# A change to a kernel

A Trainium2 kernel in Tile. Each change is traced through the code before it is run; then its result is given, and at the end why.

## The reference

~~~python
import jax, jax.numpy as jnp
from jax import lax
import numpy as np
D_MODEL = 1024
BATCH = 1
SEQ = 1024
DEPTH = 2
CTX_LEN = 256
GRID_W = 64
HEAD_DIM = 64
AXIS_DIM = HEAD_DIM // 2
ATTN_WIDTH = D_MODEL // 2
N_Q_HEADS = ATTN_WIDTH // HEAD_DIM
N_KV_HEADS = N_Q_HEADS // 4
KV_WIDTH = N_KV_HEADS * HEAD_DIM
FOURIER_WIDTH = D_MODEL // 4
FOURIER_GROUP = 64
N_FOURIER_GROUPS = FOURIER_WIDTH // FOURIER_GROUP
GMLP_WIDTH = D_MODEL // 4
GMLP_HEAD = 64
N_GMLP_HEADS = GMLP_WIDTH // GMLP_HEAD
CHUNK = 128
Q_BLOCK = 128
MIX_WIDTH = ATTN_WIDTH + FOURIER_WIDTH + GMLP_WIDTH
IN_WIDTH = ATTN_WIDTH + 2 * KV_WIDTH + FOURIER_WIDTH + 2 * GMLP_WIDTH
SPLITS = [ATTN_WIDTH, ATTN_WIDTH + KV_WIDTH, ATTN_WIDTH + 2 * KV_WIDTH,
          ATTN_WIDTH + 2 * KV_WIDTH + FOURIER_WIDTH,
          ATTN_WIDTH + 2 * KV_WIDTH + FOURIER_WIDTH + GMLP_WIDTH]
D_FF = 4 * D_MODEL
ROPE_THETA = 10000.0
EPS = 1e-6
kernel_name = 'hybrid_fourier_gmlp_gqa_prefix_dit'
def rms_norm(x, g):
    xf = x.astype(jnp.float32)
    y = xf * lax.rsqrt(jnp.mean(xf * xf, axis=-1, keepdims=True) + EPS)
    return (y * g.astype(jnp.float32)).astype(x.dtype)
def modulate(h, shift, scale):
    return h * (1 + scale) + shift
def adaln(cond, w, b):
    return jnp.split(jax.nn.silu(cond) @ w + b, 6, axis=-1)
def axial_rope_tables(n, dtype):
    rows = n // GRID_W
    row = jnp.repeat(jnp.arange(rows, dtype=jnp.float32), GRID_W)
    col = jnp.tile(jnp.arange(GRID_W, dtype=jnp.float32), rows)
    inv = ROPE_THETA ** (-jnp.arange(0, AXIS_DIM, 2, dtype=jnp.float32) / AXIS_DIM)
    ar = (row[:, None] * inv)[:, None, :]
    ac = (col[:, None] * inv)[:, None, :]
    return tuple(t.astype(dtype) for t in (jnp.cos(ar), jnp.sin(ar), jnp.cos(ac), jnp.sin(ac)))
def rope_1d(x, cos, sin):
    x1, x2 = jnp.split(x, 2, axis=-1)
    return jnp.concatenate([x1 * cos - x2 * sin, x1 * sin + x2 * cos], axis=-1)
def apply_axial_rope(x, tabs):
    cr, sr, cc, sc = tabs
    xr, xc = jnp.split(x, 2, axis=-1)
    return jnp.concatenate([rope_1d(xr, cr, sr), rope_1d(xc, cc, sc)], axis=-1)
def heads(t, h):
    return t.reshape(t.shape[0], t.shape[1], h, HEAD_DIM)
def attend(q, k, v):
    s = jnp.einsum('bqkgd,btkd->bkgqt', q, k).astype(jnp.float32) * (HEAD_DIM ** -0.5)
    p = jax.nn.softmax(s, axis=-1).astype(v.dtype)
    return jnp.einsum('bkgqt,btkd->bqkgd', p, v)
def latent_attention(q, k, v):
    b, s, hq, d = q.shape
    g = hq // N_KV_HEADS
    nblk = s // Q_BLOCK
    qb = q.reshape(b, nblk, Q_BLOCK, N_KV_HEADS, g, d).transpose(1, 0, 2, 3, 4, 5)
    out = lax.map(lambda qblk: attend(qblk, k, v), qb)
    return out.transpose(1, 0, 2, 3, 4, 5).reshape(b, s, hq * d)
def context_attention(q, k, v):
    b, n, hq, d = q.shape
    g = hq // N_KV_HEADS
    return attend(q.reshape(b, n, N_KV_HEADS, g, d), k, v).reshape(b, n, hq * d)
def fourier_mix(f):
    b, n, _ = f.shape
    fg = f.astype(jnp.float32).reshape(b, n, N_FOURIER_GROUPS, FOURIER_GROUP)
    y = jnp.fft.fft2(fg, axes=(1, 3), norm='ortho').real
    return y.reshape(b, n, FOURIER_WIDTH).astype(f.dtype)
def chunk_spatial_gate(u, v, v_g, w_s, b_s):
    b, n, _ = u.shape
    u = jax.nn.gelu(u)
    vh = jax.nn.gelu(v).reshape(b, n // CHUNK, CHUNK, N_GMLP_HEADS, GMLP_HEAD)
    vh = rms_norm(vh, v_g.reshape(N_GMLP_HEADS, GMLP_HEAD))
    sp = jnp.einsum('hpq,bcqhd->bcphd', w_s, vh) + b_s.T[None, None, :, :, None]
    return u * sp.reshape(b, n, GMLP_WIDTH)
def squared_relu_mlp(h, w1, w2):
    return jnp.square(jax.nn.relu(h @ w1)) @ w2
def layer(x, ctx, c, c_ctx, w_ada, b_ada, g1, g2, w_in, q_g, k_g, v_g, w_s, b_s, w_out, w1, w2, update_ctx):
    sh1, sc1, gt1, sh2, sc2, gt2 = [m[:, None, :] for m in adaln(c, w_ada, b_ada)]
    csh1, csc1, cgt1, csh2, csc2, cgt2 = adaln(c_ctx, w_ada, b_ada)
    px = modulate(rms_norm(x, g1), sh1, sc1) @ w_in
    pc = modulate(rms_norm(ctx, g1), csh1, csc1) @ w_in
    qx, kx, vx, fx, ux, gvx = jnp.split(px, SPLITS, axis=-1)
    qc, kc, vc, fc, uc, gvc = jnp.split(pc, SPLITS, axis=-1)
    tabs = axial_rope_tables(x.shape[1], x.dtype)
    qx = apply_axial_rope(rms_norm(heads(qx, N_Q_HEADS), q_g), tabs)
    kx = apply_axial_rope(rms_norm(heads(kx, N_KV_HEADS), k_g), tabs)
    kc = rms_norm(heads(kc, N_KV_HEADS), k_g)
    vx = heads(vx, N_KV_HEADS)
    vc = heads(vc, N_KV_HEADS)
    k_all = jnp.concatenate([kc, kx], axis=1)
    v_all = jnp.concatenate([vc, vx], axis=1)
    mix_x = jnp.concatenate([latent_attention(qx, k_all, v_all),
                             fourier_mix(fx),
                             chunk_spatial_gate(ux, gvx, v_g, w_s, b_s)], axis=-1) @ w_out
    x = x + gt1 * mix_x
    x = x + gt2 * squared_relu_mlp(modulate(rms_norm(x, g2), sh2, sc2), w1, w2)
    if update_ctx:
        qc = rms_norm(heads(qc, N_Q_HEADS), q_g)
        mix_c = jnp.concatenate([context_attention(qc, kc, vc),
                                 fourier_mix(fc),
                                 chunk_spatial_gate(uc, gvc, v_g, w_s, b_s)], axis=-1) @ w_out
        ctx = ctx + cgt1 * mix_c
        ctx = ctx + cgt2 * squared_relu_mlp(modulate(rms_norm(ctx, g2), csh2, csc2), w1, w2)
    return x, ctx
def setup_inputs(seed: int = 0) -> dict:
    key = jax.random.key(seed)
    ks = jax.random.split(key, 17)
    f32 = jnp.float32
    n = lambda k, s: jax.random.normal(k, s, dtype=f32)
    return {
        'x': n(ks[0], (BATCH, SEQ, D_MODEL)),
        'c': n(ks[1], (BATCH, D_MODEL)),
        'ctx': n(ks[2], (BATCH, CTX_LEN, D_MODEL)),
        'c_ctx': n(ks[3], (D_MODEL,)),
        'w_ada': n(ks[4], (DEPTH, D_MODEL, 6 * D_MODEL)) * (0.5 * D_MODEL ** -0.5),
        'b_ada': n(ks[5], (DEPTH, 6 * D_MODEL)) * 0.01,
        'norm1_g': 1.0 + 0.02 * n(ks[6], (DEPTH, D_MODEL)),
        'norm2_g': 1.0 + 0.02 * n(ks[7], (DEPTH, D_MODEL)),
        'w_in': n(ks[8], (DEPTH, D_MODEL, IN_WIDTH)) * D_MODEL ** -0.5,
        'q_norm_g': 1.0 + 0.02 * n(ks[9], (DEPTH, HEAD_DIM)),
        'k_norm_g': 1.0 + 0.02 * n(ks[10], (DEPTH, HEAD_DIM)),
        'gmlp_v_g': 1.0 + 0.02 * n(ks[11], (DEPTH, GMLP_WIDTH)),
        'w_spatial': n(ks[12], (DEPTH, N_GMLP_HEADS, CHUNK, CHUNK)) * CHUNK ** -0.5,
        'b_spatial': n(ks[13], (DEPTH, N_GMLP_HEADS, CHUNK)) * 0.02,
        'w_out': n(ks[14], (DEPTH, MIX_WIDTH, D_MODEL)) * MIX_WIDTH ** -0.5,
        'w_mlp1': n(ks[15], (DEPTH, D_MODEL, D_FF)) * D_MODEL ** -0.5,
        'w_mlp2': n(ks[16], (DEPTH, D_FF, D_MODEL)) * D_FF ** -0.5,
    }
def reference(x, c, ctx, c_ctx, w_ada, b_ada, norm1_g, norm2_g, w_in, q_norm_g, k_norm_g, gmlp_v_g,
              w_spatial, b_spatial, w_out, w_mlp1, w_mlp2):
    for l in range(DEPTH):
        x, ctx = layer(x, ctx, c, c_ctx, w_ada[l], b_ada[l], norm1_g[l], norm2_g[l], w_in[l],
                       q_norm_g[l], k_norm_g[l], gmlp_v_g[l], w_spatial[l], b_spatial[l], w_out[l],
                       w_mlp1[l], w_mlp2[l], l < DEPTH - 1)
    return x
_drawn_inputs = setup_inputs
def setup_inputs(seed=0):
    import zlib
    import numpy as np
    out = dict(_drawn_inputs(seed))
    spreads = {}
    factors = {'ctx': 8.0,
     'c_ctx': 2.922,
     'b_ada': 2.698,
     'norm1_g': 8.0,
     'norm2_g': 4.478,
     'q_norm_g': 8.0,
     'k_norm_g': 8.0,
     'gmlp_v_g': 8.0,
     'b_spatial': 8.0}
    for name, (base, spread) in spreads.items():
        noise = np.random.default_rng([zlib.crc32(name.encode()), seed]).standard_normal(out[name].shape)
        drawn = base * np.exp(spread * noise) if base else spread * noise
        out[name] = __import__('jax').numpy.asarray(drawn.astype(out[name].dtype))
    for name, factor in factors.items():
        out[name] = (out[name] * factor).astype(out[name].dtype)
    return out
~~~

## The kernel

This version passes the check below. Parts that the changes do not touch are left out, as marked.

~~~python
from contextlib import ExitStack
import numpy as np
import concourse.bass as bass
import concourse.tile as tile
from concourse import mybir
from concourse._compat import with_exitstack
from concourse.masks import make_identity
from concourse.tile_scheduler import get_on_chip_tiles_written_by_instruction
F32 = mybir.dt.float32
F32R = mybir.dt.float32r
BF16 = mybir.dt.bfloat16
AF = mybir.ActivationFunctionType
ALU = mybir.AluOpType
AX = mybir.AxisListType
P = 128
D = 1024
KC = D // P
# ... lines 18 to 22 left out
NFF = DFF // P
NP = NFF // 2
POOLT = (1, 3)
FSUM = ((2, 1, 6), (2, 6))
YSUM = (1, 3)
HD = 64
# ... lines 29 to 37 left out
WTAG = ("W1", "W2")
MIX_ORDER = (4, 5, 6, 7, 0, 1, 2, 3)
DEPTH = 2
# ... lines 41 to 49 left out
WG = (0, 1)
# ... lines 51 to 59 left out
QUADS = [(0, 1, 2, 3), (4, 5, 6, 7), (8, 9)]
# ... lines 61 to 63 left out
    for _ in range(2):
# ... lines 65 to 99 left out
def allocate_in_order(tc, first, tag_of):
    seen, last = set(), {}
    for ins in tc.nc.cur_bb.bb.instructions[first:]:
        for t in get_on_chip_tiles_written_by_instruction(ins):
# ... lines 104 to 106 left out
            seen.add(t.name)
            prev = last.get(tag)
            if prev is not None and prev is not ins:
                tc.add_manual_dep(ins, prev.name,
                                  mybir.DependencyInfo(mybir.DependencyClass.NoSync, mybir.DependencyReason.DATA),
                                  reason="slot order")
            last[tag] = ins
@with_exitstack
def hybrid_block_kernel(ctx: ExitStack, tc: tile.TileContext, a: dict, out: bass.AP):
# ... lines 116 to 123 left out
    def alloc(tag, shape, dt):
        cnt[0] += 1
        tag_of[f"{tag}_{cnt[0]}"] = tag
        return sb.tile([P] + list(shape), dt, tag=tag, bufs=BUFS[tag], name=f"{tag}_{cnt[0]}")
    def S(*shape, dt=F32):
        return alloc("S", shape, dt)
    def L(*shape, dt=F32):
        return alloc("L", shape, dt)
    def T(*shape, dt=F32R):
        return alloc("T", shape, dt)
    def M(*shape, dt=F32):
        return alloc("M", shape, dt)
    def R(*shape):
        return alloc("R", shape, F32)
    def small(tag, shape, bufs, dt=F32):
        cnt[0] += 1
        tag_of[f"{tag}_{cnt[0]}"] = tag
        return sb.tile([P] + list(shape), dt, tag=tag, bufs=bufs, name=f"{tag}_{cnt[0]}")
# ... lines 142 to 147 left out
    V, A, E, G = nc.vector, nc.scalar, nc.tensor, nc.gpsimd
    def load(dst, src):
        nc.sync.dma_start(dst, src)
    def store(dst, src):
        nc.sync.dma_start(dst, src)
    def pair(mk, w):
        if 2 * w <= 512:
            t = mk(2, w, dt=F32R)
            return t[:, 0], t[:, 1]
        return mk(w, dt=F32R), mk(w, dt=F32R)
# ... lines 158 to 161 left out
    def mm3(o, lh, ll, rh, rl, first, last):
        E.matmul(o, lh, rh, start=first, stop=False)
        E.matmul(o, lh, rl, start=False, stop=False)
        E.matmul(o, ll, rh, start=False, stop=last)
    bg = []
    bgp = []
    def pump(n=1, q=bg):
        while n > 0 and q:
            try:
                next(q[0])
                n -= 1
            except StopIteration:
                q.pop(0)
    def finish_bg():
        for q in (bgp, bg):
            while q:
                pump(1, q)
    def step(g, n=1):
        for _ in range(n):
            next(g, None)
    def run(g):
        for _ in g:
# ... lines 184 to 189 left out
    G.memset(ones, 1.0)
    cc = M(P)
    load(cc[0:8, :], a["c"].rearrange("o (k p) -> (o k) p", p=P))
    load(cc[8:16, :], a["c_ctx"].rearrange("(k p) -> k p", p=P))
    cps = PB(512)
    E.transpose(cps[:, 0:16], cc[0:16, :], ident[0:16, 0:16])
    sil = small("sil", [16], 1)
    A.activation(sil, cps[:, 0:16], AF.Silu)
    silr = small("silr", [KC, 4], 1, F32R)
    A.copy(silr[:, :, 0:2], sil.rearrange("p (j k) -> p k j", j=2))
    V.tensor_sub(silr[:, :, 2:4], sil.rearrange("p (j k) -> p k j", j=2), silr[:, :, 0:2])
    mods = {}
    gn1, gn2, bcol = {}, {}, {}
    def ada_constants():
        for nm, dct in (("norm1_g", gn1), ("norm2_g", gn2)):
            raw = M(P)
            load(raw[0:16, :], a[nm].rearrange("l (k p) -> (l k) p", p=P))
# ... lines 207 to 212 left out
        raw = M(P)
        load(raw[0:96, :], a["b_ada"].rearrange("l (k p) -> (l k) p", p=P))
# ... lines 215 to 220 left out
    def mod_cols(l, grp, c0, n, cols):
        if (l, grp) not in mods:
            mods[l, grp] = small(f"mod{grp}", [2, KC], 2)
        for j, src in enumerate(cols):
            mt = mods[l, grp][:, j, c0:c0 + n]
            V.tensor_add(mt, src, bcol[l][:, grp * KC + c0:grp * KC + c0 + n])
            if grp in (1, 4):
                gn = gn1[l] if grp == 1 else gn2[l]
                V.scalar_tensor_tensor(mt, mt, 1.0, gn[:, c0:c0 + n], ALU.add, ALU.mult)
    def ada_on_pe(l, groups, quarter):
        ws = []
        for g in groups:
            for half in range(2):
                w = L(4, 256)
                ws.append(w)
                rows = a["w_ada"][l, 4 * half * P:4 * (half + 1) * P, g * D + quarter * 256:g * D + (quarter + 1) * 256]
                load(w, rows.rearrange("(k p) n -> p k n", p=P))
        yield
        parts = []
        for w in ws:
            for k2 in range(2):
                raw = w[:, 2 * k2:2 * k2 + 2, :]
                h, lo = S(2, 256, dt=F32R), S(2, 256, dt=F32R)
                A.copy(h, raw)
                (G if k2 in RAMPG else V).tensor_tensor(lo, raw, h, ALU.subtract)
                parts += [(h[:, kk], lo[:, kk]) for kk in range(2)]
        yield
        pr = PB(2, 256)
        for i, (h, lo) in enumerate(parts):
            gi, k = divmod(i, KC)
            E.matmul(pr[0:4, gi, :], silr[:, k, :], h, start=(k == 0), stop=False)
            E.matmul(pr[0:2, gi, :], silr[:, k, 0:2], lo, start=False, stop=(k == KC - 1))
        yield
        r = M(2, 256)
        A.copy(r[0:4], pr[0:4])
        tp = PB(2, 2, 4)
        for gi, g in enumerate(groups):
            for i in range(2):
                E.transpose(tp[:, gi, i, :], r[0:4, gi, i * P:(i + 1) * P], ident[0:4, 0:4])
            cols = small("acol", [2, 2], 1)
            V.tensor_copy(cols, tp[:, gi, :, 2:4])
# ... lines 262 to 274 stand in the diff
                        V.tensor_scalar_mul(ac[j], w[:, kk, :], s)
                    else:
                        V.scalar_tensor_tensor(ac[j], w[:, kk, :], s, ac[j], ALU.mult, ALU.add)
            yield None
        yield ac
    def ada_cols(l, grp, quarter, ac):
        tp = PB(2, 2)
        for j, x in enumerate(ac):
# ... lines 283 to 292 stand in the diff
                ada_cols(l, *prev)
# ... lines 294 to 299 stand in the diff
    def slow_sums(l, c0, ac, mk_t, mk_w, act):
        n = ac.shape[1]
        for i in range(KC // 2):
            w = mk_w(2, 256)
            load(w, a["w_ada"][l, 2 * i * P:2 * (i + 1) * P, c0:c0 + 256].rearrange("(k p) n -> p k n", p=P))
            for kk in range(2):
                k = 2 * i + kk
                t = ac if k == 0 else mk_t(n, 256)
                if act:
                    for j in range(n):
                        A.activation(t[:, j, :], w[:, kk, :], AF.Copy, scale=sil[:, j * 8 + k:j * 8 + k + 1])
                else:
                    G.tensor_tensor(t, bc(w[:, kk, :].unsqueeze(1), [P, n, 256]),
                                    bc(sil[:, k:k + 8 * (n - 1) + 1:8].unsqueeze(2), [P, n, 256]), ALU.mult)
                if k:
                    G.tensor_tensor(ac, ac, t, ALU.add)
                yield
    def streams(ac):
        return [ac[:, j, :] for j in range(ac.shape[1])]
    def ada_slow(l, units):
        for grp, quarter in units:
            ac = S(2, 256)
            yield from slow_sums(l, grp * D + quarter * 256, ac, S, S, False)
            for _ in range(POOL_LAG):
                yield
            ada_cols(l, grp, quarter, streams(ac))
            yield
    def ada_early(l, units):
        acs = []
        for i, (grp, quarter) in enumerate(units):
# ... lines 330 to 332 left out
            yield from slow_sums(l, grp * D + quarter * 256, acs[-1], lambda *s: T(*s, dt=F32), R, True)
        yield True
        for (grp, quarter), ac in zip(units, acs):
            ada_cols(l, grp, quarter, streams(ac))
            yield
    def gate_row(l, dst):
        for quarter in range(4):
            c0 = 5 * D + quarter * 256
            ac = S(1, 256)
            yield from slow_sums(l, c0, ac, S, S, False)
            for _ in range(POOL_LAG):
                yield
            bias = M(256)
            load(bias, bc(a["b_ada"][l:l + 1, c0:c0 + 256], [P, 256]))
            o = PB(512)
            E.matmul(o[:, 0:256], ones, ac[:, 0, :], start=True, stop=True)
            V.tensor_add(dst[quarter // 2][:, (quarter % 2) * 256:(quarter % 2) * 256 + 256], o[:, 0:256], bias)
            yield
    def rstd_chain(dst, ssq, n, inv_n):
# ... lines 352 to 355 left out
        V.tensor_scalar(v, ssq, inv_n, EPS, ALU.mult, ALU.add)
# ... lines 357 to 359 left out
        V.scalar_tensor_tensor(t, v, -0.5, t, ALU.mult, ALU.mult)
        V.scalar_tensor_tensor(dst, t, 1.5, r, ALU.add, ALU.mult)
    class Rows:
        def __init__(self, qi):
            self.w = len(QUADS[qi]) * P
            self.per = D // self.w
            self.t = []
        def grow(self):
            self.t.append(L(self.per, self.w))
        def chunk(self, k):
            return self.t[k // self.per][:, k % self.per, :]
        def move(self, dram, out):
            if not out:
                self.t = []
            for i in range(KC // self.per):
                d = dram[:, i * D:(i + 1) * D]
                if out:
                    store(d, flat(self.t[i]))
                else:
                    self.grow()
                    load(flat(self.t[i]), d)
        def row(self, dram, i):
# ... lines 382 to 384 left out
            load(flat(self.t[i]), dram[:, i * D:(i + 1) * D])
    def spread(rs, n, w):
        rw = M(4, P)
# ... lines 388 to 393 left out
    def scaled(x, rb, am, bm, j, y, pool):
        w = x.w
        for k in range(KC):
            t = M(512)
            V.scalar_tensor_tensor(t[:, :w], x.chunk(k), am[:, j, k:k + 1], rb[:, :w], ALU.mult, ALU.mult)
            h, lo = pair(S, w)
            A.activation(h, t[:, :w], AF.Identity, bias=bm[:, j, k:k + 1])
            if pool and k % 2:
                A.activation(t[:, :w], t[:, :w], AF.Identity, bias=bm[:, j, k:k + 1])
                G.tensor_tensor(lo, t[:, :w], h, ALU.subtract)
            else:
                V.scalar_tensor_tensor(lo, t[:, :w], bm[:, j, k:k + 1], h, ALU.add, ALU.subtract)
            y[0].append(h)
            y[1].append(lo)
            yield
    def square_sum(acc, x, k):
# ... lines 410 to 412 left out
        else:
            sq = M(512)
            A.activation(sq[:, :w], x.chunk(k), AF.Square)
            G.tensor_tensor(acc[:, :w], acc[:, :w], sq[:, :w], ALU.add)
    def norm(x, acc, mod, j, y, pool=False):
# ... lines 418 to 422 left out
        rstd_chain(rs[:, :n], cs[:, :n], n, 1.0 / D)
# ... lines 424 to 426 left out
    def row_stats(x, acc, res):
# ... lines 428 to 432 left out
        rstd_chain(rs[:, :n], cs[:, :n], n, 1.0 / D)
# ... lines 434 to 437 left out
    def keep(l, qi, x):
        xdram[l, qi] = DR(f"x_{l}_{qi}", P, KC * x.w)
        x.move(xdram[l, qi], True)
    def norm_tokens(qi, y):
# ... lines 442 to 445 left out
        for i, t in enumerate(q):
            xt = R(D) if qi == 2 else L(D)
            load(xt, a["x"][0, t * P:(t + 1) * P, :] if t < NT else a["ctx"][0, (t - NT) * P:(t - NT + 1) * P, :])
            toks.append(xt)
        for i in range(n):
            junk = M(D, dt=BF16)
# ... lines 452 to 454 left out
        for i in range(KC // x.per):
# ... lines 456 to 474 left out
    def split_cols(mk, src, c0, w, stage=R):
        for k2 in range(KC // 2):
            raw = stage(2, w)
            load(raw, src[2 * k2 * P:(2 * k2 + 2) * P, c0:c0 + w].rearrange("(k p) n -> p k n", p=P))
            for kk in range(2):
                h, lo = mk(w)
# ... lines 481 to 485 left out
    def k_pair(two=("W1", "W2")):
        tags = iter([two[0]] * 4 + [two[1]] * 4)
        def mk(w):
            tag = next(tags)
            return alloc(tag, [w], F32R), alloc(tag, [w], F32R)
# ... lines 491 to 496 left out
        V.reduce_sum(ssq, sq3, axis=AX.X)
# ... lines 498 to 501 left out
    def split_raw(raw, tag, sub=None):
        hs, ls = [], []
        for half in range(2):
# ... lines 505 to 507 left out
            lo = alloc(tag, [512], F32R)
# ... lines 509 to 512 left out
    def layer(l, ys, norms, bank):
        last = l == DEPTH - 1
# ... lines 515 to 582 left out
        for pi in range(5):
            ts = (2 * pi, 2 * pi + 1)
            w = 512 if ts[0] in tiles else 256
            if l == 0 and pi == 0:
                jobs = [(PB(512), t) for t in QUADS[0]]
                it = proj(jobs, wk, w)
# ... lines 589 to 611 left out
            else:
                wk += list(wk_gen)
                jobs = [(PB(512), t) for t in ts]
# ... lines 615 to 675 left out
        def gmlp_in(qi):
# ... lines 677 to 684 left out
            for i in range(0, n, at_once):
                jobs = [(PB(512), t) for t in q[i:i + at_once]]
# ... lines 687 to 691 left out
        def gmlp_norm(qi):
# ... lines 693 to 707 left out
            for j in range(2):
                h, lo = S(2, 4, HD, dt=F32R), S(2, 4, HD, dt=F32R)
# ... lines 710 to 741 left out
        def fourier():
            th, tl = {}, {}
            def table(nm, c0):
                for mt in range(2):
                    h, lo = w_pair(512)
# ... lines 747 to 749 left out
            def zsplit(src):
                h = S(2, 256, dt=F32R)
                A.copy(h, src)
                lo = S(2, 256, dt=F32R)
                (G if ZG[l] else V).tensor_tensor(lo, src, h, ALU.subtract)
                return h, lo
            def pos_dft(terms, ch):
# ... lines 757 to 766 left out
                lo = S(512, dt=F32R)
# ... lines 768 to 854 left out
        def keys_values(qi):
# ... lines 856 to 862 left out
            for h in range(2):
                kk = bc(kv[:, 0:n, h * HD:(h + 1) * HD].unsqueeze(2), [P, n, 2, HD])
# ... lines 865 to 1046 left out
        after = []
# ... lines 1048 to 1107 left out
        def split_mix(qi, ks):
            w = len(QUADS[qi]) * P
            for k in ks:
# ... lines 1111 to 1114 left out
                else:
                    if k % 2 == 0:
                        raw = R(2, 512)
                        for kk in range(2):
                            load(raw[:, kk, :w], mixd[qi, k + kk][:, :w])
                    src = raw[:, k % 2, :w]
                h, lo = pair(S, w)
                A.copy(h, src[:, :w])
                (G if MIXG[l] else V).tensor_tensor(lo, src[:, :w], h, ALU.subtract)
                mix[qi, k] = h, lo
                yield
        def mix_out(x, wts, qi, d):
            hs, ls = wts
            o = PB(512)
            for i, k in enumerate(MIX_ORDER):
                f = slice((k % 4) * P, (k % 4 + 1) * P)
                mm3(o[:, :x.w], hs[k // 4][:, f], ls[k // 4][:, f], *mix[qi, k], i == 0, i == KC - 1)
# ... lines 1132 to 1135 left out
            V.scalar_tensor_tensor(x.chunk(d), o[:, :x.w], mods[l, 2][:, j, d:d + 1], x.chunk(d), ALU.mult, ALU.add)
# ... lines 1137 to 1141 left out
        def early_out(qs):
            x = {}
            for qi in qs:
                yield from split_mix(qi, MIX_ORDER)
                ssum[qi] = S(512)
                x[qi] = Two(qi)
                xmid[qi] = DR(f"xm_{l}_{qi}", P, KC * x[qi].w)
            ahead = [split_rows(a["w_out"][l], 0, WTAG[0], G if WG[l] else V)]
            for d in range(KC):
                wts = ahead.pop(0)
                if d + 1 < KC:
                    ahead.append(split_rows(a["w_out"][l], d + 1, WTAG[(d + 1) % 2], G if WG[l] else V))
                for qi in qs:
                    if d % 2 == 0:
                        w = x[qi].w
                        t = R(2, w) if qi == 0 else S(2, w)
                        load(flat(t), xdram[l, qi][:, d * w:(d + 2) * w])
# ... lines 1159 to 1173 left out
        for i, _ in enumerate(gmlp_in(0)):
            if i % GPUMP == 0:
                pump(1)
# ... lines 1177 to 1185 left out
        for i, _ in enumerate(gmlp_in(1)):
# ... lines 1187 to 1191 left out
            if l == 0:
                if i % GPUMP == 0:
                    pump(1)
# ... lines 1195 to 1198 left out
        if l == 0:
            run(early_ada)
            while bg:
                pump()
        if not last:
            side = chain(gmlp_norm(1), gmlp_out(0))
            for i, _ in enumerate(gmlp_in(2)):
                step(att if i < ATTN else side, 1 if i < ATTN else 2)
            run(side)
            bg.append(gmlp_out(1))
            bg.append(gmlp_norm(2))
            bg.append(gmlp_out(2))
        else:
            run(gmlp_out(0))
            bg.append(gmlp_norm(1))
            bg.append(gmlp_out(1))
        bg.append(fourier())
        grow2 = []
        if last:
            grow2 += [S(512), S(512)]
# ... lines 1219 to 1221 left out
        for ri in att:
            if (0, 3) in mixa and not filled:
                while bg:
                    pump()
                bg.append(early_out([0] if last else [0, 2]))
                filled = True
            if ri >= 0:
                due += PUMP[l][0 if ri < NH else 1]
                pump(int(due))
                due -= int(due)
                duep += BGP[l]
                pump(int(duep), bgp)
# ... lines 1234 to 1236 left out
        early = [0] if last else [0, 2]
# ... lines 1238 to 1242 left out
        xmid[1] = None if last else DR(f"xm_{l}_1", P, KC * 512)
        ssum[1] = T(512, dt=F32)
        xtok = {qi: DR(f"xt_{qi}", P, 4, D) for qi in range(2)} if last else {}
        def to_tokens(qi, k):
            tp = PB(512)
            for i in range(4):
                E.transpose(tp[:, i * P:(i + 1) * P], xm[qi].chunk(k)[:, i * P:(i + 1) * P], ident)
            m = T(4, P, dt=F32)
            A.copy(flat(m), tp)
            store(xtok[qi][:, :, k * P:(k + 1) * P], m)
        ysum = {i: [] for i in range(1, 8)}
        def modulated(qi, rb, k):
            x = xm[qi].chunk(k)
            t = M(512)
            V.scalar_tensor_tensor(t, x, mods[l, 4][:, 0, k:k + 1], rb, ALU.mult, ALU.mult)
            A.activation(x, t, AF.Identity, bias=mods[l, 3][:, 0, k:k + 1])
            return x
        def y_split(i, src, mk):
            h, lo = pair(S, 512) if mk is S else l_pair(512)
            A.copy(h, src)
            V.tensor_sub(lo, src, h)
            ysum[i].append((h, lo))
        def y_sum(c, x, y, op):
            t = M(512)
# ... lines 1267 to 1280 stand in the diff
                else:
                    y_split(4, y_sum(1, x, xm[0].chunk(k - 4), ALU.subtract), S)
                yield
        def norm_second():
            res = []
            for _ in row_stats(xm[1], ssum[1], res):
                yield
            x0, x1 = xm[0].chunk, xm[1].chunk
            for c in range(4):
                y_split(5, modulated(1, res[0], 4 + c), S)
                yield
            for c in range(4):
                y_split(1, y_sum(c, x0(c), x1(4 + c), ALU.add), S)
                yield
            for c in range(4):
                y_split(7, y_sum(c, x0(4 + c), x1(4 + c), ALU.add), L)
# ... lines 1297 to 1300 left out
            for c in range(0, 4, 2):
                ts = [y_sum(c + i, x0(c + i), x1(c + i), ALU.add) for i in range(2)]
                yield
                for t in ts:
                    y_split(6, t, L)
                yield
        def by_turns(g, h, n):
            for i, _ in enumerate(g):
                if i in (n, n + 2):
                    step(h)
                yield
            yield from h
        side = norm_first()
# ... lines 1314 to 1324 stand in the diff
                t = R(KC, P)
                load(t, src)
                for half in range(2):
# ... lines 1328 to 1368 stand in the diff
                if last and i == 1 and d:
                    to_tokens(1, d - 1)
# ... lines 1371 to 1377 stand in the diff
        hq = {}
        def put(i, p, t):
            store(tdram[i][:, p * 512:(p + 1) * 512], t)
        def combine(p):
            b11, b12, b21, b22 = (hq.pop((p, b)) for b in (11, 12, 21, 22))
            put(2, p, b11)
            put(5, p, b22)
            for n, (i, x, y, op) in enumerate(((4, b21, b11, ALU.subtract), (3, b12, b22, ALU.subtract),
                                               (1, b11, b22, ALU.add), (6, b11, b12, ALU.add),
                                               (7, b21, b22, ALU.add))):
                t = alloc("W2", [512], F32)
                (G if n in POOLT else V).tensor_tensor(t, x, y, op)
                put(i, p, t)
        fbank, fsum = {}, {}
        BANK = {2: "a", 4: "a", 5: "g", 3: "g", 1: "b", 7: "b", 6: "d"}
        def relu2(p, b, src, t=None):
            t = t or T(512, dt=F32)
            A.activation(t, src, AF.Relu)
            A.activation(t, t, AF.Square)
            hq[p, b] = t
        def first_product(i, p):
            if i in cops:
                f, half, whose = cops[i]
                h, lo = wparts[whose, p]
                if (p, "c") not in fbank:
                    fbank[p, "c"] = [PB(2, 256), 0]
                o, n = fbank[p, "c"]
                for c in range(4):
# ... lines 1406 to 1409 left out
                    E.matmul(o[:, f, :], lo[:, cs], yh, start=False, stop=(n == 3 and c == 3), skip_group_check=True)
                fbank[p, "c"][1] += 1
                return after_context if n == 3 else None
            bk = BANK[i]
            new = (p, bk) not in fbank
            if new:
                fbank[p, bk] = PB(512)
            h, lo = wparts[i, p]
            for c in range(4):
                cs = slice(c * P, (c + 1) * P)
                yh, yl = ysum[i][c]
                o = fbank[p, bk]
                E.matmul(o, h[:, cs], yh, start=(new and c == 0), stop=False, skip_group_check=True)
                E.matmul(o, h[:, cs], yl, start=False, stop=False, skip_group_check=True)
                E.matmul(o, lo[:, cs], yh, start=False, stop=(c == 3), skip_group_check=True)
            return after_product
        def after_context(i, p):
            o = flat(fbank.pop((p, "c"))[0])
            t = T(512, dt=F32)
            A.activation(t, o, AF.Relu)
            V.tensor_mul(t, o, t)
            store(cdram[:, p * 512:(p + 1) * 512], t)
# ... lines 1432 to 1449 stand in the diff
                relu2(p, 11, t, t)
            if i == 3:
                V.tensor_add(fsum[p, 1], o, fsum[p, 1])
                relu2(p, 12, o)
            if i == 6:
                t = T(512, dt=F32)
                V.tensor_add(t, o, fsum[p, 1])
                relu2(p, 22, t, t)
                combine(p)
        prods = {1: ((11, 22), ALU.add, ((1, 1, 1), (2, 2, 1))), 2: ((21, 22), ALU.add, ((2, 1, 1), (2, 2, -1))),
                 3: ((11,), None, ((1, 2, 1), (2, 2, 1))), 4: ((22,), None, ((1, 1, 1), (2, 1, 1))),
                 5: ((11, 12), ALU.add, ((1, 1, -1), (1, 2, 1))), 6: ((21, 11), ALU.subtract, ((2, 2, 1),)),
                 7: ((12, 22), ALU.subtract, ((1, 1, 1),))}
        turns = (4, 2, 3, 5, 1, 7, 6) if last else (4, 2, 1, 5, 7, 3, 6)
        items = [(i, c) for i in turns for c in range(NP)]
        ares, anow, traw, parts_of = {}, {}, {}, {}
        def a_load(b, c):
            i, k = divmod(b, 10)
            src = w2d[(c + NP * (k - 1)) * P:(c + NP * (k - 1) + 1) * P, (i - 1) * 512:i * 512]
            if i != k:
                t = alloc("W2", [512], F32)
            else:
                t = S(512)
            load(t, src)
            return t
        def fetch(n):
            i, c = items[n]
            if c % 2 == 0:
                traw[i, c] = R(2, 512)
                load(flat(traw[i, c]), tdram[i][:, c * 512:(c + 2) * 512])
            for b in prods[i][0]:
                if b in (11, 22):
                    if (b, c) not in ares:
                        ares[b, c] = a_load(b, c)
                else:
                    anow[b, c] = a_load(b, c)
        def split(n):
            i, c = items[n]
            src = traw[i, c - c % 2][:, c % 2]
            th, tl = T(512), T(512)
            A.copy(th, src)
            V.tensor_sub(tl, src, th)
            bs = [ares[b, c] if b in (11, 22) else anow.pop((b, c)) for b in prods[i][0]]
            if len(bs) == 1:
                s = bs[0]
            else:
                s = M(512)
                G.tensor_tensor(s, bs[0], bs[1], prods[i][1])
            sh = alloc("W1", [512], F32R)
            A.copy(sh, s)
            sl = alloc("W1", [512], F32R)
            V.tensor_sub(sl, s, sh)
            parts_of[n] = th, tl, sh, sl
        def product(n, b, o):
# ... lines 1504 to 1506 left out
            if last:
                mm3(o, th[:, f], tl[:, f], sh, sl, c == 0, c == NP - 1)
            else:
                mm3(o, sh[:, f], sl[:, f], th, tl, c == 0, c == NP - 1)
        ngate = None
        if not last:
            ngate = small("ngate", [KC], 1)
            V.tensor_scalar_mul(ngate, mods[l, 5][:, 0, :], -1.0)
        z = {}
        def out_tile(i, j, b):
            t = (j - 1) * 4 + b
            if t not in z:
                z[t] = L(D)
            return z[t][:, (i - 1) * 512:i * 512]
        seen = set()
        def take(o, i, j, b, sign):
            if not last:
                x, k = xm[j - 1], 4 * (i - 1) + b
                gate = mods[l, 5][:, 0, k:k + 1] if sign > 0 else ngate[:, k:k + 1]
                V.scalar_tensor_tensor(x.chunk(k), o, gate, x.chunk(k), ALU.mult, ALU.add)
                return
            t = out_tile(i, j, b)
            if (i, j, b) not in seen:
                seen.add((i, j, b))
                A.mul(t, o, float(sign))
            else:
                V.tensor_tensor(t, t, o, ALU.add if sign > 0 else ALU.subtract)
        def settle(i, j, b, done):
            t = (j - 1) * 4 + b
            h = slice((i - 1) * 512, i * 512)
            x = S(512)
            load(x, xtok[t // 4][:, t % 4, h])
            zt = out_tile(i, j, b)
            G.tensor_tensor(zt, zt, grow2[i - 1], ALU.mult)
            G.tensor_tensor(zt, zt, x, ALU.add)
            if done:
                store(out[0, t * P:(t + 1) * P, h], zt)
        def end_row(o, b):
            t = 4 + b
            zt = out_tile(2, 2, b)
            for h in range(2):
                hs = slice(h * 256, (h + 1) * 256)
                m = M(256)
                V.tensor_mul(m, o[:, hs], grow2[1][:, hs])
                V.tensor_add(zt[:, hs], zt[:, hs], m)
# ... lines 1552 to 1564 stand in the diff
                if last and (i, p) == (2, 1):
                    to_tokens(1, KC - 1)
# ... lines 1567 to 1573 stand in the diff
            while pending:
                f, it = pending.pop(0)
# ... lines 1576 to 1586 stand in the diff
                    fetch((5, 1, 4, 7).index(i))
        for f, it in pending:
# ... lines 1589 to 1594 stand in the diff
        ny = {qi: ([], []) for qi in range(3)}
        def finish_quad(qi):
            x = xm[qi]
            nsum[qi] = S(512)
            for k in range(KC):
                square_sum(nsum[qi], x, k)
                yield
            keep(l + 1, qi, x)
            nnorm[qi] = norm(x, nsum[qi], lambda: (mods[l + 1, 1], mods[l + 1, 0]), 0 if qi < 2 else 1, ny[qi],
                             qi == 0)
            if qi == 0:
                yield from nnorm[0]
        for n, (i, c) in enumerate(items):
            if n + 4 < len(items):
                fetch(n + 4)
            if n + 2 < len(items):
                split(n + 2)
            if not last and 4 <= n < 12:
                xm[(n - 4) // 4].row(xmid[(n - 4) // 4], n % 4)
            if c == 0:
                banks = [PB(512) for _ in range(4)]
            tail = last and i == turns[-1]
            if tail and c >= NP - 3:
                if c < NP - 1:
                    continue
                assert not todo
                for b in range(4):
                    for cc in range(NP - 3, NP):
                        product(n - NP + 1 + cc, b, banks[b])
                    end_row(banks[b], b)
                continue
            for b in range(4):
                product(n, b, banks[b])
            parts_of.pop(n)
            if c > 1 or todo:
                for _ in range(1 if len(todo) < 8 else 2):
                    if todo:
# ... lines 1632 to 1638 stand in the diff
                        todo.append(lambda o=banks[b], ti=ti, tj=tj, b=b, sign=sign: take(o, ti, tj, b, sign))
                if last:
                    ready = {2: ((2, 1, True),), 5: ((1, 2, True),), 7: ((1, 1, True),),
                             1: ((2, 2, False),)}.get(i, ())
                    for b in range(4):
                        for ti, tj, done in ready:
                            todo.append(lambda ti=ti, tj=tj, b=b, done=done: settle(ti, tj, b, done))
                elif i == 7:
                    side = finish_quad(0)
        while todo and last:
            todo.pop(0)()
        if not last:
# ... lines 1651 to 1653 left out
            def fetch_ctx(c):
                raw = [S(512) for _ in range(2)]
                for half in range(2):
                    load(raw[half], w2d[c * P:(c + 1) * P, half * 512:(half + 1) * 512])
                m = S(256)
                load(m, cdram[:, (c % NP) * 512 + (c // NP) * 256:(c % NP) * 512 + (c // NP + 1) * 256])
                return raw, m
            def split_ctx(c, raw, m):
                th, tl = pair(T, 256)
# ... lines 1663 to 1665 left out
                for half in range(2):
# ... lines 1667 to 1669 left out
                    else:
                        sh, sl = alloc("W1", [512], F32R), alloc("W1", [512], F32R)
# ... lines 1672 to 1676 left out
            ahead = [split_ctx(c, *raws.pop(0)) for c in range(2)]
            wk, wk_gen = [], None
            banks = [PB(2, 256) for _ in range(4)]
            for c in range(NFF):
                if c + 4 < NFF:
                    raws.append(fetch_ctx(c + 4))
                if c + 2 < NFF:
                    ahead.append(split_ctx(c + 2, *raws.pop(0)))
                th, tl, ws = ahead.pop(0)
                for k in range(KC):
# ... lines 1687 to 1696 left out
                if c >= 20 and len(wk) < 4 and c % 3 == 0:
                    if wk_gen is None:
                        wk_gen = split_cols(k_pair(("W2", "W1")), a["w_in"][l + 1], 512, 512, L)
                    wk.append(next(wk_gen))
            for k in range(KC):
                V.scalar_tensor_tensor(x.chunk(k), banks[k // 2][:, k % 2, :], mods[l, 5][:, 1, k:k + 1], x.chunk(k),
                                       ALU.mult, ALU.add)
# ... lines 1704 to 1710 left out
    units = [(g, q) for g in (2, 4, 3, 5) for q in range(4)]
    bg.append(ada_units(0, [(g, q, 2) for g, q in units[:NDVE]], L))
    early_ada = ada_early(0, units[NDVE:NDVE + NEARLY])
    bgp.append(ada_slow(0, units[NDVE + NEARLY:]))
# ... lines 1715 to 1718 left out
_INS = ["x", "c", "ctx", "c_ctx", "w_ada", "b_ada", "norm1_g", "norm2_g", "w_in", "q_norm_g", "k_norm_g",
        "gmlp_v_g", "w_spatial", "b_spatial", "w_out", "w_mlp1", "w_mlp2"]
def kernel(**inputs):
# ... lines 1722 to 1727 left out
    data.update(_constants())
# ... lines 1729 to 1731 left out
    res = nc.dram_tensor("out_x", (1, SEQ, D), F32, kind="ExternalOutput").ap()
# ... lines 1733 to 1736 left out
~~~

## The check

Each version is built for the chip and then run in the instruction-level simulator with its race detector on. The run must end, and the outputs must be finite and agree with the reference within bounds. A version can fail by a data race, a semaphore race, a deadlock, NaN or inf, wrong values, a read of memory that it has not written, or a refusal by the build. The simulator fills memory that was never written with NaN and refuses most reads of bytes that still belong to an earlier tile. Tile gives a tile its slot at its first write; tiles of one tag take their slots in the order in which the code first writes them, while other ready work may be reordered; a deadlock over slots is found when the kernel is built. The race detector takes semaphore waits and drains, with what follows from them, as order. Queue order serves between TensorE's matmuls and transposes, except in the row-tile case below; on another engine it does not order a compute instruction's write after an earlier compute instruction's read, whatever the distance. It also counts as data races, when nothing orders them, two engines on one PSUM bank and 32-partition quadrant, reads included; two matmuls from different row tiles of one tiling mode into one bank and quadrant; and two Pool instructions in which different Q7 cores both read or both write the same 16 partitions, the cores being counted from each operand's start partition. A wait on an engine's compute instruction covers its earlier compute instructions. Most reads of SBUF or PSUM bytes last written under another tensor's name are refused, padding included.

## Change 1, to the kernel above

~~~diff
--- before.py
+++ after.py
@@ -262,13 +262,13 @@
             V.tensor_add(cols, tp[:, gi, :, 0:2], cols)
             mod_cols(l, g, quarter * 2, 2, [cols[:, :, j] for j in range(2)])
         yield
-    def ada_sums(l, c0, nj, mk, per):
+    def ada_sums(l, c0, nj, mk):
         ac = [alloc("pB", [256], F32) for _ in range(nj)]
-        for k0 in range(0, KC, per):
-            w = mk(per, 256)
-            load(w, a["w_ada"][l, k0 * P:(k0 + per) * P, c0:c0 + 256].rearrange("(k p) n -> p k n", p=P))
-            for kk in range(per):
-                k = k0 + kk
+        for k4 in range(2):
+            w = mk(4, 256)
+            load(w, a["w_ada"][l, 4 * k4 * P:(4 * k4 + 4) * P, c0:c0 + 256].rearrange("(k p) n -> p k n", p=P))
+            for kk in range(4):
+                k = 4 * k4 + kk
                 for j in range(nj):
                     s = sil[:, j * 8 + k:j * 8 + k + 1]
                     if k == 0:
@@ -283,10 +283,10 @@
             for i in range(2):
                 E.matmul(tp[:, j, i:i + 1], x[:, i * P:(i + 1) * P], ones[:, 0:1], start=True, stop=True)
         mod_cols(l, grp, quarter * 2, 2, [tp[:, j, :] for j in range(len(ac))])
-    def ada_units(l, units, mk, per=4):
+    def ada_units(l, units, mk):
         prev = None
         for grp, quarter, nj in units:
-            for ac in ada_sums(l, grp * D + quarter * 256, nj, mk, per):
+            for ac in ada_sums(l, grp * D + quarter * 256, nj, mk):
                 if ac is None:
                     yield
             if prev is not None:
@@ -294,6 +294,38 @@
                 yield
             prev = grp, quarter, ac
         yield
+        yield
+        ada_cols(l, *prev)
+        yield
+    def ada_flow(l, units, mk):
+        jobs = [(u, k) for u in units for k in range(0, KC, 2)]
+        def fetch(n):
+            (grp, quarter, _), k = jobs[n]
+            w = mk(2, 256)
+            c0 = grp * D + quarter * 256
+            load(w, a["w_ada"][l, k * P:(k + 2) * P, c0:c0 + 256].rearrange("(k p) n -> p k n", p=P))
+            return w
+        w = fetch(0)
+        prev = None
+        yield
+        for n, ((grp, quarter, nj), k0) in enumerate(jobs):
+            nxt = fetch(n + 1) if n + 1 < len(jobs) else None
+            if k0 == 0:
+                ac = [alloc("pB", [256], F32) for _ in range(nj)]
+            for kk in range(2):
+                k = k0 + kk
+                for j in range(nj):
+                    s = sil[:, j * 8 + k:j * 8 + k + 1]
+                    if k == 0:
+                        V.tensor_scalar_mul(ac[j], w[:, kk, :], s)
+                    else:
+                        V.scalar_tensor_tensor(ac[j], w[:, kk, :], s, ac[j], ALU.mult, ALU.add)
+            w = nxt
+            if k0 == 2 and prev is not None:
+                ada_cols(l, *prev)
+            if k0 == KC - 2:
+                prev = grp, quarter, ac
+            yield
         yield
         ada_cols(l, *prev)
         yield
@@ -1267,14 +1299,12 @@
             (G if c in YSUM else V).tensor_tensor(t, x, y, op)
             return t
         def norm_first():
-            if last:
-                for k in range(KC):
-                    to_tokens(0, k)
-                    yield
             res = []
             for _ in row_stats(xm[0], ssum[0], res):
                 yield
             for k in range(KC):
+                if last:
+                    to_tokens(0, k)
                 x = modulated(0, res[0], k)
                 if k < 4:
                     y_split(2, x, S)
@@ -1314,11 +1344,11 @@
         if not last:
             side = by_turns(side, norm(xm[2], ssum[2], lambda: (mods[l, 4], mods[l, 3]), 1, y2[2]), N2AT)
         raws = {}
-        def w1_load(p, which):
+        def w1_load(p, which, tag=None):
             src = w1d[:, (p + NP * which) * P:(p + NP * which + 1) * P].rearrange("(k p) f -> p k f", p=P)
-            if p % 2 and which:
+            if tag or (p % 2 and which):
                 for half in range(2):
-                    t = alloc("W2", [4, P], F32)
+                    t = alloc(tag or "W2", [4, P], F32)
                     load(t, src[:, 4 * half:4 * half + 4, :])
                     raws[p, which, half] = flat(t)
             else:
@@ -1328,41 +1358,53 @@
                     raws[p, which, half] = flat(t[:, 4 * half:4 * half + 4, :])
         fops = {2: ((1, 0), (1, 1), ALU.add), 5: ((0, 0), (0, 1), ALU.add), 1: ((0, 0), (1, 1), ALU.add),
                 4: ((1, 1),), 7: ((0, 1), (1, 1), ALU.subtract), 3: ((0, 0),), 6: ((1, 0), (0, 0), ALU.subtract),
-                "21": ((1, 0),), "12": ((0, 1),), "11": ((0, 0),)}
-        cops = {"c22": (1, 1, 4), "21": (1, 0, "21"), "c11": (0, 0, 3), "12": (0, 1, "12"), "11": (0, 0, "11")}
+                "21": ((1, 0),), "12": ((0, 1),), "11": ((0, 0),), "22": ((1, 1),)}
+        cops = {"c22": (1, 1, 4), "21": (1, 0, "21"), "c11": (0, 0, 3), "12": (0, 1, "12"), "11": (0, 0, "11"), "22": (1, 1, "22")}
         if last:
-            seq = [(i, p) for i in (2, 4, 5, 1, 7, 3, 6) for p in range(2)]
-            seq += [(i, p) for p in range(2, NP) for i in (2, 5, 1, 4, 7, 3, 6)]
+            seq = [(i, p) for i in (2, 4) for p in range(3)]
+            rest, usual = (5, 1, 3, 7, 6), (2, 5, 1, 4, 7, 3, 6)
         else:
-            seq = [(2, 0), (2, 1)] + [(i, p) for p in range(2) for i in (4, "c22", "21", "11", "12")]
-            seq += [(i, p) for i in (5, 1, 7, 3, 6) for p in range(2)]
-            seq += [(i, p) for p in range(2, NP) for i in (2, 5, 1, 4, "c22", "21", 7, 3, "c11", "12", 6)]
-        to_split = [it for it in seq if it[0] in fops]
+            seq = [(2, 0), (2, 1), (2, 2)] + [(i, p) for p in range(2) for i in (4, "c22", "21", "11", "12")] + [(4, 2)]
+            rest, usual = (5, 1, "22", "21", 7, 3, "c11", "12", 6), (2, 5, 1, 4, "c22", "21", 7, 3, "c11", "12", 6)
+        seq += [(i, p) for i in (5, 1, 7, 3, 6) for p in range(2)]
+        seq += [(i, 2) for i in rest]
+        seq += [(i, p) for p in range(3, NP) for i in usual]
+        ahead = [(5, 0), (5, 1)]
+        to_split = [it for it in seq if it[0] in fops and it not in ahead]
         wparts = {}
         nsplit = [0]
-        def split_next():
-            i, p = to_split[nsplit[0]]
-            nsplit[0] += 1
+        def split_block(i, p, tag):
             op = fops[i]
             bs = [raws[(p,) + b] for b in op if isinstance(b, tuple)]
             if len(bs) == 1:
                 s = bs[0]
             else:
                 s = M(512)
-                (G if i in FSUM[l] else V).tensor_tensor(s, bs[0], bs[1], op[2])
-            h = alloc("W1", [512], F32R)
+                (G if i in FSUM[l] and p > 1 else V).tensor_tensor(s, bs[0], bs[1], op[2])
+            h = alloc(tag, [512], F32R)
             A.copy(h, s)
-            lo = alloc("W1", [512], F32R)
+            lo = alloc(tag, [512], F32R)
             V.tensor_sub(lo, s, h)
             wparts[i, p] = h, lo
+        def split_next():
+            i, p = to_split[nsplit[0]]
+            nsplit[0] += 1
+            split_block(i, p, "W1")
         for d in range(KC):
             if d + 2 < KC:
                 wout.append(split_rows(a["w_out"][l], d + 2, WTAG[d % 2]))
+            if d == KC - 3:
+                w1_load(0, 0)
+                w1_load(1, 0)
+                w1_load(0, 1)
+                w1_load(2, 1, "T")
+                split_block(5, 0, "T")
             if d == KC - 2:
-                w1_load(0, 1)
                 w1_load(1, 1)
-                w1_load(0, 0)
+                split_block(5, 1, "T")
                 split_next()
+                split_next()
+            if d == KC - 1:
                 split_next()
             for i, _ in enumerate(mix_out(xm[1], wout[d], 1, d)):
                 step(side)
@@ -1371,7 +1413,6 @@
             if d % 2 and not last:
                 store(xmid[1][:, (d - 1) * 512:(d + 1) * 512], flat(xm[1].t[d // 2]))
         run(side)
-        w1_load(1, 0)
         split_next()
         tdram = {i: DR(f"t{i}_{l}", P, NP * 512) for i in range(1, 8)}
         cdram = None if last else DR(f"tc_{l}", P, NFF * 256)
@@ -1432,18 +1473,17 @@
         def after_product(i, p):
             o = fbank[p, BANK[i]]
             if i in (2, 5, 1):
-                m = fsum[p, i] = alloc("W2", [512], F32)
+                m = fsum[p, i] = alloc("T" if (i, p) == (2, 2) else "W2", [512], F32)
                 A.copy(m, o)
             if i == 5:
-                G.tensor_tensor(fsum[p, 2], fsum[p, 2], fsum[p, 5], ALU.add)
+                V.tensor_tensor(fsum[p, 2], fsum[p, 2], fsum[p, 5], ALU.add)
             if i == 1:
                 G.tensor_tensor(fsum[p, 1], fsum[p, 1], fsum[p, 2], ALU.subtract)
-            if i in (4, 5) and (p, 21) not in hq and (i == 4):
-                relu2(p, 21, o)
             if i in (4, 5):
                 fsum[p, "n"] = fsum.get((p, "n"), 0) + 1
                 if fsum[p, "n"] == 2:
                     V.tensor_tensor(fsum[p, 5], fbank[p, "a"], fsum[p, 2], ALU.subtract)
+                    relu2(p, 21, fbank[p, "a"])
             if i == 7:
                 t = T(512, dt=F32)
                 V.tensor_add(t, o, fsum[p, 5])
@@ -1552,13 +1592,13 @@
                 store(out[0, t * P:(t + 1) * P, 512 + h * 256:512 + (h + 1) * 256], zt[:, hs])
         side2 = norm_second()
         if not last:
-            bg.append(ada_units(l + 1, [(g, q, 2 if g < 2 else 1) for g in range(5) for q in range(4)], M, 2))
-        ahead_of = {(2, 1): 1, (4, 0): 1, (5, 1): 2, (1, 0): 2, (1, 1): 2, (7, 0): 2, (7, 1): 2, (3, 0): 2, (3, 1): 2}
+            bg.append(ada_flow(l + 1, [(g, q, 2) for g in range(2) for q in range(4)], M))
+        ahead_of = {(2, 1): 1, (4, 0): 1, (5, 1): 2, (1, 0): 2, (1, 1): 2, (7, 0): 2, (7, 1): 2, (3, 0): 2}
         if last:
-            ahead_of.update({(4, 1): 4, (5, 0): 2})
+            ahead_of.update({(4, 1): 4, (4, 2): 2, (5, 0): 2})
         else:
             ahead_of.update({(k, 0): 1 for k in ("c22", "21", "11", "12")})
-            ahead_of.update({("c22", 1): 1, ("11", 1): 1})
+            ahead_of.update({(4, 1): 1, ("21", 1): 1, ("12", 1): 1, (4, 2): 1})
         pending = []
         for n, (i, p) in enumerate(seq):
             if p < 2:
@@ -1567,7 +1607,8 @@
                 step(side2, ahead_of.get((i, p), 0))
                 if (i, p) == (6, 0):
                     run(side2)
-            own = to_split.index((i, p)) if (i, p) in to_split else nsplit[0] - 3
+            if (i, p) in to_split:
+                own = to_split.index((i, p))
             while nsplit[0] < min(own + 3, len(to_split)):
                 split_next()
             follow = first_product(i, p)
@@ -1576,11 +1617,12 @@
                 f(*it)
             if follow:
                 pending.append((follow, (i, p)))
-            if i in (5, 4) and p > 0 and p + 1 < NP and (i == 5) == (p > 1):
-                w1_load(p + 1, 1)
-            if i in (1, 4) and p > 0 and p + 1 < NP and (i == 1) == (p > 1):
-                w1_load(p + 1, 0)
-            if not last and p > 1 and i in BANK:
+            if (i, p) == (3, 1):
+                w1_load(2, 1)
+                w1_load(2, 0)
+            if p > 1 and i in (5, 1) and p + 1 < NP:
+                w1_load(p + 1, 1 if i == 5 else 0)
+            if not last and p > 2 and i in (2, 1, 7, 6):
                 pump(1)
             if p == NP - 1:
                 if i in (5, 1, 4, 7):
@@ -1589,6 +1631,10 @@
             split(0)
             split(1)
             f(*it)
+        if not last:
+            while bg:
+                pump()
+            bg.append(ada_flow(l + 1, [(g, q, 1) for g in range(2, 5) for q in range(4)], S))
         todo = []
         side = None
         nsum, nnorm = {}, {}
@@ -1632,7 +1678,8 @@
                         todo.pop(0)()
             if side is not None and not todo:
                 step(side, 2)
-            pump(1)
+            if n % 2 == 0:
+                pump(1)
             if c == NP - 1:
                 for b in range(4):
                     for ti, tj, sign in prods[i][2]:
~~~

### Trace

1. Hunks in order.
- `ada_sums`/`ada_units`: the `per` parameter goes and loads are always 4 blocks.
- `ada_flow` is new: tiles `mk(2, 256)`, accumulators "pB", PSUM through `ada_cols`.
- `norm_first`: `to_tokens(0, k)` moves into the main loop (PB, "T").
- `w1_load`: optional tag.
- `fops`/`cops`/`seq`: a "22" entry, product p=2 of 2 and 4 moved early, (5,0) and (5,1) taken out of `to_split`.
- `split_block`: tag argument, used with "T" and "W1".
- d loop: loads and splits at d=5, 6, 7.
- `after_product`: fsum[2,2] in "T", one add from G to V, `relu2(p, 21)` later.
- `ahead_of`, `own`, the w1 prefetch and the pump rates change. A second `ada_flow` uses S.

2. `ada_flow` values. `jobs` has 4 entries per unit, k=0,2,4,6. First trip: `w = fetch(0)`, then a yield, then `nxt = fetch(1)`, and k=0 writes `ac[j]` with `tensor_scalar_mul`. k=1 to 7 accumulate. Middle trip, second unit, k0=2: `ada_cols(l, *prev)` reads the previous list; `ac` was rebound to a new list at k0=0, so `prev` is intact. Last: `nxt` is None, `prev` is set at k0=6, and the trailing `ada_cols` flushes it. At most 4 pB tiles live together (two units of nj=2), as many as `ada_units` holds when it flushes after the next unit's sums. All 8 blocks enter once.

3. Are the next layer's mods complete in time? Groups 0 and 1 are 8 units: 1+32+2 = 35 yields. Pumps come for p=3..15 at i in (2, 1, 7, 6), 13*4 = 52, and `while bg: pump()` drains anyway. Groups 2 to 4 are 12 units: 1+48+2 = 51 yields. The item loop has 7*16 = 112 trips, and `n % 2 == 0` gives 56 pumps. In the non-last layer no `continue` skips them. 56 covers 51, and `finish_quad` needs only groups 0 and 1.

4. Held tiles of `ada_flow`. One M tile crosses a yield, with a second during a pump; the M(512) of `split_block` is consumed at once, so two slots rotate. In the second phase two S tiles join the 32 residents (`ares` 11 and 22, 16 each). What is the S capacity? BUFS is left out, but the first phase keeps ysum 2, 4, 5, 1 in S, 4*4*2 = 32 tiles, beside the context's 8 y2 tiles. Forty exceeds 34. `finish_quad(0)` starts after i=7, the last user of 22, which returns 16 slots.

5. `norm_first` in the last layer: `to_tokens(0, k)` reads `xm[0].chunk(k)` by transposes before `modulated` overwrites that chunk through `A.activation(x, t, ...)`. The recorded write-after-read orders them. For k>=4 `y_sum` reads chunk k-4, already modulated as before.

6. Which raws exist at each split? At d=5 (0,0), (1,0), (0,1) go to R and (2,1) to T; split (5,0) reads raws (0,0,·). At d=6 (1,1) goes to W2; split (5,1) reads (1,0,·). The W1 splits (2,0) and (2,1) read (0,1,·) and (1,1,·). At d=7 comes (2,2), reading (2,1,·), and after the loop (4,0). All are loaded. Later, at (3,1) with own+3, the splits reach (6,1), the final reader of any p<2 raw; then `w1_load(2, 1)` and `w1_load(2, 0)` run. Split (5,2) comes at (6,0), after them. (4,2) read the T copy earlier, and "22" reads the reload of the same DRAM bytes. From (5,2) on, p+1 loads precede use.

7. `own` at (5,0): it keeps 5 (last layer), so nsplit is 8 and (1,0), (1,1) are split. At (1,0) own=6. No wpart is missing. W1 holds four pairs before (2,0), and the fifth comes at (2,2), after the (2,0) products. The eight slots are implied by `k_pair`, which puts four pairs under each tag.

8. Side steps. `ahead_of[(4, 2)]` sits under `if p < 2:`, so it never fires. Does ysum[5] still fill? Last layer: 1+1+4+2 = 8 by (5,0), the earlier count. Other layer: 1+1+4+3 = 9 against 8 before. At (1,0), (7,0) and (3,0) the totals are 12, 16, 20 (13, 17, 21 in the other), not below the old ones. The dropped (3,1) steps feed ysum[6], completed by `run(side2)` at (6,0) before its product.

9. PSUM arithmetic. A follow runs one item after its product. (2,2) is copied at (4,0), before (4,2) accumulates into bank a. For p=2 in the last layer the order is 5, 1, 3, 7, 6: the copy of 5 is emitted at item 1, before 3 adds to bank g; the copy of 1 is emitted at item 3, before 7 adds to bank b. In the other layer "22" separates 1 and 7. After both 4 and 5, `fsum[p, 5]` = a - (2+5), and `relu2(p, 21, fbank[p, "a"])` reads the completed 2+4. For p>=3 the second is 4, as before. Item 3 before 7 touches fsum[p,1] only, while 7 uses fsum[p,5]. Context p=2 uses "22", "21", "c11", "12": four entries, n reaches 3, halves (1,1), (1,0), (0,0), (0,1). The start flags are in left-out lines.

10. Banks live: a0, a1, a2, c0, c1 early; later a2, g0, g1, b0, b1 plus d0, with a0 and a1 released after the (5,·) follows and the c banks after their context follows. At most eight.

11. T slots are the tight place. Passing code at the phase end: `split(0)`, `split(1)` take 4, hq 11, 21, 12 hold 3, and the 22 tile is the eighth in written order, so likely at least 8 exist. New early peak: ssum[1] 1, raws (2,1) 2, wparts (5,0) and (5,1) 4, one `to_tokens` tile: 8. At (4,0) fsum[2,2] takes a T slot, the token tile draining through its store. In the other layer `after_context(0)` at (4,1): raws 1 (half 1, for the (4,2) split), wparts 4, fsum[2,2] 1, t 1 = 7. ssum[1] is gone, since step 8 needs `row_stats` done within four steps and seven have run.

12. T at the 22 tile of p=0: hq 21, 11, 12 for two p is 6, fsum[2,2] 1, t 1 = 8; `combine(0)` then frees four. Moving `relu2(p, 21)` past 5 keeps it clear of the (5,·) wparts. It fits exactly.

13. W2: raws (1,1) 2 and fsum[0..1; 2, 5, 1] 6 = 8; fsum[2,2] sits in T. The combine tiles come after (6,1)'s split and fsum[·,2]'s final reader. R: three w1 tiles from d=5, all `split_rows` calls being already emitted; the old code also had three live before its products. At (1,2) three again.

14. Engines: the `V.tensor_tensor` add on fsum is SBUF only; no Pool operand is in PSUM; T tiles of [4, P] F32 take 2 KiB like the others.

15. Weighing: no race, missing key or wrong sum appears. The riskiest new use is the long-held T tiles, matched by the count of eight that the `split(0)`/`split(1)` transition already reaches in written order. Remaining doubt is in the left-out BUFS and helper lines. The forecast is a pass.

Verdict before the run: it passes the check (chance of passing: 80 in 100).

### Result

The version passed the check. It also gave the right result on a Trainium2 chip.

## Why change 1 passed

A near version gave wrong values:

~~~text
output 0 (1, 1024, 1024): relative error 1.391e-01 (under 2e-2 is asked for); farthest at (0, 595, 372): 5.4707183837890625 for 53.957054138183594
~~~

From that version to this one:

~~~diff
--- before.py
+++ after.py
@@ -1363,5 +1363,5 @@
         if last:
             seq = [(i, p) for i in (2, 4) for p in range(3)]
-            rest, usual = (5, 1, 7, 3, 6), (2, 5, 1, 4, 7, 3, 6)
+            rest, usual = (5, 1, 3, 7, 6), (2, 5, 1, 4, 7, 3, 6)
         else:
             seq = [(2, 0), (2, 1), (2, 2)] + [(i, p) for p in range(2) for i in (4, "c22", "21", "11", "12")] + [(4, 2)]
~~~

The change moves products 2 and 4 of p=2 forward, so the last layer needs a new p=2 order. Products 1 and 7 share a bank: `BANK` gives both "b". `first_product` starts the bank only when `new`, so 7 adds onto 1. The loop calls `first_product(i, p)` and only then pops the earlier item's follow. The `A.copy(m, o)` that saves product 1 is therefore written after the next item's matmuls. Another item must stand between 1 and 7, a rule that comes from the code.

`rest, usual = (5, 1, 3, 7, 6), ...` supplies it: the copy of 1 is written after 3, which uses bank g, and before 7. Product 5, also in bank g, is copied after 1's matmuls, before 3 adds to it.

The near version had `(5, 1, 7, 3, 6)`. There `fsum[2, 1]` took products 1 and 7 together and carried the excess into block 22 of p=2. Block 12 is read straight from bank g by `relu2(p, 12, o)`, and block 11 adds the whole bank to `fsum[p, 5]`; both are untouched. Dependencies follow the written order, so the result was finite and unraced, matching the relative error of 1.391e-01. The message names no product; the link rests on the single differing line. The non-last layer has "22" and "21" between 1 and 7, and `usual` has 4.

The trace in hindsight. Step 9 decided it: "the copy of 1 is emitted at item 3, before 7 adds to bank b" is the condition that the near version breaks, and it also closes 5 against 3. Recounted: 35, 52, 51 and 56 in step 3; 8 and 9 side steps in step 8; eight T tiles in steps 11 and 12.

Step 15 named the T tiles as the riskiest use and not the bank order. Steps 4, 7 and 11 inferred capacities of S, W1 and T because BUFS is left out, and step 9 left the context start flags open. Step 10's "At most eight" itemises only part of the banks. The pass settles that the slots and banks sufficed and that the context values came out right.

To carry over. When a change reorders products that accumulate in one shared PSUM bank and each read-out is written one item late, check for every p that another item separates a product whose partial sum is saved from the next product in its bank.
